# A change to a kernel

A Trainium2 kernel in Tile for eight cores. Each change is traced through the code before it is run; then its result is given, and at the end why.

## The inputs

From the reference program:

~~~python
D_MODEL = 1024
BATCH = 1
SEQ = 1024
DEPTH = 1
CHUNK = 64
Q_BLOCK = 128
MEM_LEN = 256
POOL_WIDTH = D_MODEL
POOL_WINDOWS = (2, 4, 8, 16)
POOL_GROUPS = len(POOL_WINDOWS)
POOL_GROUP_DIM = POOL_WIDTH // POOL_GROUPS
DIFF_HEADS = 8
DIFF_HEAD_DIM = 64
DIFF_WIDTH = DIFF_HEADS * 2 * DIFF_HEAD_DIM
LAMBDA_INIT_BASE = 0.8
LAMBDA_INIT_AMP = 0.6
LAMBDA_INIT_RATE = 0.3
REL_BUCKETS = 32
REL_MAX_DIST = 128
CROSS_HEADS = 4
CROSS_HEAD_DIM = D_MODEL // CROSS_HEADS
D_FF = 4 * D_MODEL
IN_WIDTH = POOL_WIDTH + 3 * DIFF_WIDTH
EPS = 1e-6
NEG_INF = -1e30
kernel_name = "hybrid_pool_diffattn_gated_encoder"
_drawn_inputs = setup_float32
def setup_float32(seed: int = 0) -> dict:
    key = jax.random.key(0)
    ks = jax.random.split(key, 32)
    f32 = jnp.float32
    def nrm(k, shape, fan_in):
        return jax.random.normal(k, shape, f32) * (fan_in ** -0.5)
    def gain(k, shape):
        return 1.0 + 0.05 * jax.random.normal(k, shape, f32)
    L = DEPTH
    return {
        "x": jax.random.normal(ks[0], (BATCH, SEQ, D_MODEL), f32),
        "mem": jax.random.normal(ks[1], (BATCH, MEM_LEN, D_MODEL), f32),
        "norm_mix_g": gain(ks[2], (L, D_MODEL)),
        "w_in": nrm(ks[3], (L, D_MODEL, IN_WIDTH), D_MODEL),
        "w_pool_group": nrm(ks[4], (L, POOL_GROUPS, POOL_GROUP_DIM, POOL_GROUP_DIM), POOL_GROUP_DIM),
        "pool_scale": gain(ks[5], (L, POOL_WIDTH)),
        "w_a_proj": nrm(ks[6], (L, POOL_WIDTH, D_MODEL), POOL_WIDTH),
        "lambda_q1": 0.1 * jax.random.normal(ks[7], (L, DIFF_HEAD_DIM), f32),
        "lambda_k1": 0.1 * jax.random.normal(ks[8], (L, DIFF_HEAD_DIM), f32),
        "lambda_q2": 0.1 * jax.random.normal(ks[9], (L, DIFF_HEAD_DIM), f32),
        "lambda_k2": 0.1 * jax.random.normal(ks[10], (L, DIFF_HEAD_DIM), f32),
        "subln_g": gain(ks[11], (L, 2 * DIFF_HEAD_DIM)),
        "rel_bias": 0.1 * jax.random.normal(ks[12], (REL_BUCKETS, DIFF_HEADS), f32),
        "w_b_proj": nrm(ks[13], (L, DIFF_WIDTH, D_MODEL), DIFF_WIDTH),
        "w_gate": nrm(ks[14], (L, D_MODEL, 2 * D_MODEL), D_MODEL),
        "b_gate": 0.01 * jax.random.normal(ks[15], (L, 2 * D_MODEL), f32),
        "w_out": nrm(ks[16], (L, D_MODEL, D_MODEL), D_MODEL),
        "norm_cross_g": gain(ks[17], (L, D_MODEL)),
        "norm_mem_g": gain(ks[18], (L, D_MODEL)),
        "w_cq": nrm(ks[19], (L, D_MODEL, D_MODEL), D_MODEL),
        "w_ckv": nrm(ks[20], (L, D_MODEL, 2 * D_MODEL), D_MODEL),
        "w_co": nrm(ks[21], (L, D_MODEL, D_MODEL), D_MODEL),
        "norm_mlp_g": gain(ks[22], (L, D_MODEL)),
        "w_ff1": nrm(ks[23], (L, D_MODEL, D_FF), D_MODEL),
        "w_ff2": nrm(ks[24], (L, D_FF, D_MODEL), D_FF),
        "final_norm_g": gain(ks[25], (D_MODEL,)),
    }
def setup_float32(seed=0):
    import zlib
    import numpy as np
    out = dict(_drawn_inputs(seed))
    spreads = {}
    factors = {'lambda_k1': 200.0,
     'lambda_q2': 8.0,
     'lambda_k2': 8.0,
     'subln_g': 2.698,
     'b_gate': 8.0,
     'norm_cross_g': 8.0,
     'norm_mem_g': 8.0,
     'lambda_q1': 64.0,
     'norm_mlp_g': 6.488}
    for name, (base, spread) in spreads.items():
        noise = np.random.default_rng([zlib.crc32(name.encode()), seed]).standard_normal(out[name].shape)
        drawn = base * np.exp(spread * noise) if base else spread * noise
        out[name] = __import__('jax').numpy.asarray(drawn.astype(out[name].dtype))
    for name, factor in factors.items():
        out[name] = (out[name] * factor).astype(out[name].dtype)
    return out
def setup_inputs():
    return {k: jnp.asarray(v).astype(jnp.bfloat16) for k, v in setup_float32(0).items()}
~~~

## The kernel

This version passes the check below. Parts that the changes do not touch are left out, as marked.

~~~python
import numpy as np
import concourse.bass as bass
from concourse import mybir
from concourse.replica_groups import get_cc_xor_peer_info
AX = ("core_a", "core_b", "hbm")
BF = mybir.dt.bfloat16
F16 = mybir.dt.float16
F32 = mybir.dt.float32
AF = mybir.ActivationFunctionType
ALU = mybir.AluOpType
XAX = mybir.AxisListType.X
EPS = 1e-6
# ... lines 13 to 53 left out
def kernel(tc, ins, outs):
    nc = tc.nc
    out = outs[0]
    V, S, T, P, SP = nc.vector, nc.scalar, nc.tensor, nc.gpsimd, nc.sync
    groups = [list(range(8))]
# ... lines 59 to 61 left out
    pid = nc.partition_id()
    x = ins["x"]
    w_in = ins["w_in"]
    def bcast(ap2d, n, parts=128):
        return bass.AP(ap2d.tensor, ap2d.offset, [[0, parts], [1, n]])
    def act(o, i, f=AF.Copy, **k):
        return S.activation(o, i, f, **k)
    def powr(o, ms, eps):
        act(o, ms, AF.Ln, bias=eps)
        act(o, o, AF.Exp, scale=-0.5)
    from contextlib import ExitStack
    es = ExitStack()
    with es:
        es.enter_context(tc.manual_schedule(engines={mybir.EngineType.SP}))
        W = es.enter_context(tc.sbuf_pool(name="W", bufs=6))
        K = es.enter_context(tc.sbuf_pool(name="K", bufs=1))
        dram = es.enter_context(tc.tile_pool(name="dram", bufs=1, space=bass.MemoryType.DRAM))
        S.preload_act_table_set("natural_log_exp_and_others")
        ident = K.tile([128, 128], F16, name="ident")
        identb = K.tile([128, 128], BF, name="identb")
        onesb = K.tile([128, 128], BF, name="onesb")
        V.memset(onesb[:], 1.0)
        epsc = K.tile([128, 1], F32, name="epsc")
        V.memset(epsc[:], EPS)
        rows = K.tile([64, 128], BF, name="rows")
        gT = K.tile([128, 64], F32, name="gT")
        xoT = K.tile([128, 8, 128], BF, name="xoT")
        poolA = K.tile([128, 8, 128], F16, name="poolA")
        gateA = K.tile([128, 16, 128], F16, name="gateA")
        oA = K.tile([128, 8, 128], F16, name="oA")
        gfB = K.tile([128, 1024], BF, name="gfB")
        pg = K.tile([128, 8, 256], BF, name="pg")
        tT = K.tile([128, 8, 128], F16, name="tT")
        ya = K.tile([128, 8, 128], F16, name="ya")
        xT = W.tile([128, 2, 8, 4, 128], F16, name="xT", tag="W")
        wa = W.tile([128, 8, 1024], BF, name="wa", tag="W")
        wb = W.tile([128, 8, 1024], BF, name="wb", tag="W")
        wo = W.tile([128, 8, 1024], BF, name="wo", tag="W")
        Ga = W.tile([128, 8, 8, 128], F16, name="Ga", tag="W")
        Va = W.tile([128, 8, 1024], F16, name="Va", tag="W")
        psS = es.enter_context(tc.psum_pool(name="psS", bufs=1))
        def mmt(shape=(128, 512), dt=F32):
            return psS.tile(list(shape), dt, name="mm", tag="mm", bufs=2)
        def dense_T(w, rhs, h):
            pt = mmt((128, 4, 128))
            for j in range(4):
                c0 = (h * 4 + j) * 128
                for d in range(8):
                    T.matmul(pt[:, j, :], lhsT=w[:, d, c0:c0 + 128], rhs=rhs[:, d, :], start=(d == 0), stop=(d == 7))
            return pt
        def load_ff1(j):
            SP.dma_start(f1[j][:], ins["w_ff1"][0, :, j * 1024:(j + 1) * 1024].rearrange("(t p) c -> p t c", p=128))
        with tc.sbuf_pool(name="A", bufs=1) as A:
            wst = A.tile([128, 4, 8, 128], BF, name="wst")
            wg = A.tile([128, 8, 256], BF, name="wg")
            wc = A.tile([128, 8, 768], BF, name="wc")
            wco = A.tile([128, 2, 1024], BF, name="wco")
            wcqT = A.tile([128, 2, 1024], BF, name="wcqT")
            xo = A.tile([128, 1024], BF, name="xo")
            mem = A.tile([128, 1024], BF, name="mem")
            xoN = A.tile([128, 8, 128], F16, name="xoN", tag="t1")
            mnT = A.tile([128, 8, 128], F16, name="mnT", tag="t2")
            ckT = A.tile([128, 2, 128], F16, name="ckT")
            cvT = A.tile([128, 2, 128], F16, name="cvT")
            Gr = A.tile([128, 8, 128], F16, name="Gr")
            Vr = A.tile([128, 1024], F16, name="Vr")
            pm = A.tile([128, 384], F16, name="pm")
            Bm = A.tile([128, 256], BF, name="Bm")
            qT = A.tile([128, 1024], F16, name="qT")
            kT = A.tile([128, 1024], F16, name="kT")
            vu = A.tile([128, 8, 256], F16, name="vu")
            gateT = A.tile([128, 8, 2, 128], F16, name="gateT")
            oS = A.tile([128, 8, 128], F16, name="oS")
            oSS = A.tile([128, 8], F32, name="oSS")
            ccs = ExitStack()
            cc = ccs.enter_context(tc.collective(replica_groups=groups, sems=7,
                                  shared_outs=[xT[:], poolA[:], gateA[:], oA[:], Ga[:], Va[:]]))
            def wslice(c):
                return w_in[0, :, bass.ds(pid * 128 + ((1, 2, 3, 0)[c] * 1024), 128)].rearrange("(t p) c -> p t c", p=128)
            def row_load(eng, i, nm):
                eng.dma_start(rows[i * 8:(i + 1) * 8, :], ins[nm][0, :].rearrange("(t p) -> t p", p=128))
            relb = A.tile([32, 1], BF, name="relb")
            ohs = A.tile([32, 512], F16, name="ohs")
            SP.dma_start(xo[:], x[0])
            S.dma_start(relb[:], ins["rel_bias"][:, :])
            S.dma_start(ohs[:], oh_c[:, :])
            S.dma_start(ident[:], id_c[:, :])
            row_load(S, 0, "norm_mix_g")
            P.memset(Bm[0:64, 192:256], -1e30)
            row_load(P, 3, "norm_mem_g")
            row_load(P, 2, "norm_cross_g")
            P.dma_start(rows[40:42, :], ins["b_gate"][0, :].rearrange("(t p) -> t p", p=128))
            P.dma_start(rows[42:43, :], ins["subln_g"][0:1, :])
            row_load(P, 1, "pool_scale")
            row_load(P, 4, "norm_mlp_g")
# ... lines 157 to 162 stand in the diff
            rbB = A.tile([32, 128], BF, name="rbB")
            V.tensor_copy(rbB[:], relb[:, 0:1].to_broadcast([32, 128]))
            T.matmul(fp[:], lhsT=rbB[:], rhs=ohs[:], start=True, stop=True)
            Fs = A.tile([128, 512], BF, name="Fs")
            V.tensor_copy(Fs[:], fp[:])
            fd = dram.tile([128, 512], BF, name="fd")
            S.dma_start(fd[:], Fs[:])
            fda = fd[:]
            def tok_norm(src, dstT, gcol, jk, name, on_act, sent=None):
                ss = A.tile([128, 2], F32, name=name + "s")
                if on_act:
                    act(jk, src[:], AF.Square, scale=1.0 / 32, accum_out=ss[:, 0:1])
                else:
                    V.scalar_tensor_tensor(jk, src[:], 1.0 / 1024, src[:], ALU.mult, ALU.mult, accum_out=ss[:, 0:1])
                powr(ss[:, 1:2], ss[:, 0:1], epsc[:, 0:1])
                xn = A.tile([128, 1024], F16, name="xn", tag="xn", bufs=2)
                V.tensor_scalar(xn[:], src[:], ss[:, 1:2], None, ALU.mult)
                for h in range(2):
                    pt = mmt((128, 4, 128), F16)
                    for d in range(4):
                        T.transpose(pt[:, d, :], xn[:, (h * 4 + d) * 128:(h * 4 + d + 1) * 128], ident[:])
                    V.tensor_tensor(dstT[:, h * 4:(h + 1) * 4, :], pt[:], gT[:, gcol + h * 4:gcol + h * 4 + 4].unsqueeze(2).to_broadcast([128, 4, 128]), ALU.mult)
                    if sent is not None:
                        sent(h)
            V.tensor_copy(identb[:], ident[:])
            rp = psS.tile([128, 8], BF, name="rp", tag="po")
            T.transpose(rp[:], rows[0:8, :], identb[0:8, 0:8])
            V.tensor_copy(gT[:, 0:8], rp[:])
            xinc = []
            def x_send(h):
                xinc.append(cc.remote_dma_broadcast_einops(xT[:, h].rearrange("p r t f -> p r (t f)"),
                                                           xoN[:, h * 4:(h + 1) * 4, :].rearrange("p t f -> p (t f)"),
                                                           remote_sem=cc.sems[5 + h], repeat="R p f -> S p R f"))
            tok_norm(xo, xoN, 0, wcqT[:, 0, :], "x", False, x_send)
            with tc.issue_after(cc.last_trigger.ins):
                P.memset(wc[0:1, 0, 256:257], 0.0)
            SP.dma_start(wc[:, :, 256:512], ins["w_ckv"][0, :, bass.ds(hh * 256 + 1024, 256)].rearrange("(t p) c -> p t c", p=128))
            for c in (2, 3):
                SP.dma_start(wst[:, c], wslice(c))
            S.dma_start(Bm[0:64, 0:192], bass.AP(fda.tensor, fda.offset + 127, [[511, 64], [1, 192]]))
            S.dma_start(Bm[64:128, :], bass.AP(fda.tensor, fda.offset + 127 + 64 * 511, [[511, 64], [1, 256]]))
            SP.dma_start(wc[:, :, 512:768], ins["w_cq"][0].rearrange("(t p) c -> p t c", p=128))
            SP.dma_start(wco[:], ins["w_co"][0].rearrange("(t p) c -> p t c", p=128))
            SP.dma_start(wg[:], ins["w_gate"][0].rearrange("(t p) c -> p t c", p=128))
            SP.dma_start(pg[:], ins["w_pool_group"][0].rearrange("g (t p) c -> p (g t) c", p=128))
            for w_, nm in ((wa, "w_a_proj"), (wb, "w_b_proj"), (wo, "w_out")):
                SP.dma_start(w_[:], ins[nm][0].rearrange("(t p) c -> p t c", p=128))
            SP.dma_start(gfB[:], bcast(ins["final_norm_g"][:], 1024))
            f1 = [W.tile([128, 8, 1024], BF, name="f1_0", tag="W")]
            load_ff1(0)
            for h in range(2):
                cc.wait_inc(cc.sems[5 + h], xinc[h], acquire=[xT[:, h]])
            rp2 = psS.tile([128, 64], BF, name="rp2", tag="po")
            T.transpose(rp2[:, 0:43], rows[0:43, :], identb[0:43, 0:43])
            V.tensor_copy(gT[:, 8:43], rp2[:, 8:43])
            V.tensor_scalar(gT[:, 16:24], gT[:, 16:24], 1.0 / 16.0, None, ALU.mult)
# ... lines 219 to 227 stand in the diff
                    for d in range(8):
                        T.matmul(pc[:, e, :], lhsT=wc[:, d, half * 256 + e * 128:half * 256 + (e + 1) * 128], rhs=mnT[:, d, :], start=(d == 0), stop=(d == 7))
                act((ckT, cvT)[half][:], pc[:, 0:2, :])
            def wcq_fill():
                for e in range(2):
                    pt = mmt((128, 1024), BF)
                    for d in range(8):
                        T.transpose(pt[:, d * 128:(d + 1) * 128], wc[:, d, 512 + e * 128:512 + (e + 1) * 128], identb[:])
                    act(wcqT[:, e, :], pt[:])
            def G_fill():
                for h in range(2):
                    pgm = mmt((128, 4, 128))
                    for d in range(4):
                        for e in range(2):
                            dd = h * 4 + d
                            T.matmul(pgm[:, d, :], lhsT=wcqT[:, e, dd * 128:(dd + 1) * 128], rhs=ckT[:, e, :], start=(e == 0), stop=(e == 1))
                    V.tensor_tensor(Gr[:, h * 4:(h + 1) * 4, :], pgm[:], gT[:, 16 + h * 4:20 + h * 4].unsqueeze(2).to_broadcast([128, 4, 128]), ALU.mult)
            def V_fill():
                for n in range(2):
                    pvm = mmt()
                    for e in range(2):
                        T.matmul(pvm[:], lhsT=cvT[:, e, :], rhs=wco[:, e, n * 512:(n + 1) * 512], start=(e == 0), stop=(e == 1))
                    act(Vr[:, n * 512:(n + 1) * 512], pvm[:])
            def G_send():
                incs[2] = cc.remote_dma_broadcast_einops(Ga[:].rearrange("p r t f -> p r (t f)"), Gr[:].rearrange("p t f -> p (t f)"),
                                                     remote_sem=cc.sems[2], repeat="R p f -> S p R f")
            def V_send():
                incs[3] = cc.remote_dma_broadcast_einops(Va[:], Vr[:], remote_sem=cc.sems[3], repeat="R p f -> S p R f")
            ckv_fill(0)
            def xo_fill():
                for h in range(2):
                    pt = mmt((128, 4, 128), BF)
                    for d in range(4):
                        T.transpose(pt[:, d, :], xo[:, (h * 4 + d) * 128:(h * 4 + d + 1) * 128], identb[:])
                    act(xoT[:, h * 4:(h + 1) * 4, :], pt[:])
            for hf in (1, 0):
                for c in range(2):
                    pq = mmt()
                    for d in range(8):
                        T.matmul(pq[:].rearrange("p (a b) -> p a b", a=4), lhsT=wst[:, c, d, :], rhs=xT[:, d // 4, hf * 4:(hf + 1) * 4, d % 4, :], start=(d == 0), stop=(d == 7))
                    if c == 0:
                        act(qT[:, hf * 512:(hf + 1) * 512], pq[:], scale=0.125)
                    else:
                        V.tensor_copy(kT[:, hf * 512:(hf + 1) * 512], pq[:])
            ls = A.tile([128, 8], F32, name="ls")
            lj = A.tile([128, 64], F32, name="lj")
            for i in range(2):
                V.tensor_tensor(lj[:], lv[:, 2 * i, :], lv[:, 2 * i + 1, :], ALU.mult)
                V.tensor_reduce(ls[:, i:i + 1], lj[:], XAX, ALU.add)
            act(ls[:, 2:4], ls[:, 0:2], AF.Exp)
            V.tensor_tensor(ls[:, 4:5], ls[:, 2:3], ls[:, 3:4], ALU.subtract)
            V.tensor_scalar(ls[:, 4:5], ls[:, 4:5], 0.2, None, ALU.add)
            V.scalar_tensor_tensor(ls[:, 5:6], ls[:, 4:5], -1.0, ls[:, 4:5], ALU.mult, ALU.max)
            V.tensor_scalar(ls[:, 5:6], ls[:, 5:6], 1.0, None, ALU.max)
            kap = A.tile([128, 4], F32, name="kap")
            V.reciprocal(kap[:, 0:1], ls[:, 5:6])
            V.scalar_tensor_tensor(kap[:, 1:2], ls[:, 4:5], -1.0, kap[:, 0:1], ALU.mult, ALU.mult)
            V.scalar_tensor_tensor(kap[:, 2:3], kap[:, 0:1], EPS, kap[:, 0:1], ALU.mult, ALU.mult)
            def vu_fill(t):
                pv = mmt((128, 2, 256))
                for j in range(2):
                    for d in range(8):
                        T.matmul(pv[:, j, :].rearrange("p (a c) -> p a c", a=2), lhsT=xT[:, d // 4, t + j, d % 4, :], rhs=wst[:, 2:4, d, :],
                                 start=(d == 0), stop=(d == 7))
                (act if t % 4 == 0 else V.tensor_copy)(vu[:, t:t + 2, :], pv[:])
            def pool_fill():
                for h in range(2):
                    pp = mmt((128, 4, 128))
                    for j in range(4):
                        i = h * 4 + j
                        T.matmul(pp[:, j, :], lhsT=vu[:, i, 128:256], rhs=pm[:, 128:256] if i == 0 else pm[:, 0:128], start=True, stop=(i == 0))
                        if i:
                            T.matmul(pp[:, j, :], lhsT=vu[:, i - 1, 128:256], rhs=pm[:, 256:384], start=False, stop=True)
                    act(poolT[:, h * 4:(h + 1) * 4, :], pp[:])
                incs[0] = cc.remote_dma_broadcast_einops(poolA[:], poolT[:], remote_sem=cc.sems[0], rearrange="R p S f -> S p R f")
            def gate_fill(j, hf):
                pgt = mmt()
                for d in range(8):
                    T.matmul(pgt[:].rearrange("p (a b) -> p a b", a=4), lhsT=wg[:, d, j * 128:(j + 1) * 128], rhs=xT[:, d // 4, hf * 4:(hf + 1) * 4, d % 4, :], start=(d == 0), stop=(d == 7))
                th = A.tile([128, 512], F32, name="th", bufs=2)
                V.tensor_scalar(th[:], pgt[:], gT[:, 40 + j:41 + j], -80.0, ALU.add, ALU.max)
                act(th[:], th[:], AF.Exp, scale=-1.0)
                act(th[:], th[:], AF.Ln, bias=1.0)
                act(gateT[:, hf * 4:(hf + 1) * 4, j, :], th[:].rearrange("p (a b) -> p a b", a=4), AF.Exp, scale=-1.0)
            def gate_send():
                incs[1] = cc.remote_dma_broadcast_einops(
                    gateA[:].rearrange("p (r j) f -> p r (j f)", j=2), gateT[:].rearrange("p s j f -> p s (j f)"),
                    remote_sem=cc.sems[1], rearrange="R p S f -> S p R f")
            st = {}
            incs = {}
            def arrive(i, t):
                cc.wait_inc(cc.sems[i], incs[i], acquire=[t[:]])
            poolT = A.tile([128, 8, 128], F16, name="poolT", tag="xn", bufs=2)
            oT = A.tile([128, 8, 128], F16, name="oT", tag="t1")
            def scores(i):
                L = 128 * (i + 1)
                mx = A.tile([128, 2], F32, name="mx", bufs=2)
                sm = A.tile([128, 2], F32, name="sm", bufs=2)
                ps_ = []
                for m in range(2):
                    sp = psS.tile([128, 1024], F32, name="sp", tag="sp", bufs=2)
                    lo = m * 64
                    b0 = max(0, L - 256)
                    for c0 in range(0, L, 512):
                        c1 = min(L, c0 + 512)
                        T.matmul(sp[:, c0:c1], lhsT=qT[lo:lo + 64, i * 128:(i + 1) * 128], rhs=kT[lo:lo + 64, c0:c1], start=True, stop=(c1 <= b0))
                    for blk in range(b0, L, 128):
                        o0 = 256 - (L - blk)
                        last = blk + 128 == L or (blk + 128) % 512 == 0
                        T.matmul(sp[:, blk:blk + 128], lhsT=identb[:], rhs=Bm[:, o0:o0 + 128], start=False, stop=last)
                    V.tensor_reduce(mx[:, m:m + 1], sp[:, 0:L], XAX, ALU.max, negate=True)
                    pp = A.tile([128, 1024], F16, name=f"p{m}", bufs=2)
                    act(pp[:, 0:L], sp[:, 0:L], AF.Exp, bias=mx[:, m:m + 1], accum_out=sm[:, m:m + 1])
                    ps_.append(pp)
                st[i] = (ps_, sm)
            def combine(i):
                L = 128 * (i + 1)
                pm_, sm = st[i]
                wv = A.tile([128, 2], F32, name="wv", bufs=2)
                V.reciprocal(wv[:], sm[:, 0:2])
                V.tensor_tensor(wv[:], wv[:], kap[:, 0:2], ALU.mult)
                aa = A.tile([128, 1024], F16, name="aa", bufs=2)
                V.tensor_scalar(pm_[1][:, 0:L], pm_[1][:, 0:L], wv[:, 1:2], None, ALU.mult)
                V.scalar_tensor_tensor(aa[:, 0:L], pm_[0][:, 0:L], wv[:, 0:1], pm_[1][:, 0:L], ALU.mult, ALU.add)
                at = psS.tile([128, 1024], F16, name="at", tag="at")
                for j in range(i + 1):
                    T.transpose(at[:, j * 128:(j + 1) * 128], aa[:, j * 128:(j + 1) * 128], ident[:])
                aT = A.tile([128, 1024], F16, name="aT", bufs=2)
                (act if i % 2 else V.tensor_copy)(aT[:, 0:L], at[:, 0:L])
                po = psS.tile([128, 512], F32, name="po", tag="po")
                for j in range(i + 1):
                    T.matmul(po[:, 0:128], lhsT=aT[:, j * 128:(j + 1) * 128], rhs=vu[:, j, 0:128], start=(j == 0), stop=(j == i))
                act(oS[:, i, :], po[:, 0:128], AF.Square, scale=128.0 ** -0.5, accum_out=oSS[:, i:i + 1])
                V.tensor_copy(oS[:, i, :], po[:, 0:128])
            def finish(lo):
                powr(oSS[:, lo:lo + 4], oSS[:, lo:lo + 4], kap[:, 2:3])
                on = A.tile([128, 4, 128], F16, name="on")
                V.tensor_tensor(on[:], oS[:, lo:lo + 4, :], oSS[:, lo:lo + 4].unsqueeze(2).to_broadcast([128, 4, 128]), ALU.mult)
                pt = mmt((128, 4, 128), F16)
                for j in range(4):
                    T.transpose(pt[:, j, :], on[:, j, :], ident[:])
                act(oT[:, lo:lo + 4, :], pt[:], scale=gT[:, 42:43])
            def group_fill():
                for h in range(2):
                    pt = mmt((128, 4, 128))
                    for j in range(4):
                        ct = h * 4 + j
                        g, dc = ct // 2, ct % 2
                        for c in range(2):
                            T.matmul(pt[:, j, :], lhsT=pg[:, 2 * g + c, dc * 128:(dc + 1) * 128], rhs=poolA[:, 2 * g + c, :], start=(c == 0), stop=(c == 1))
                    V.tensor_tensor(tT[:, h * 4:(h + 1) * 4, :], pt[:], gT[:, 8 + h * 4:12 + h * 4].unsqueeze(2).to_broadcast([128, 4, 128]), ALU.mult)
            def ya_fill(h):
                pt = dense_T(wa, tT, h)
                V.tensor_tensor(ya[:, h * 4:(h + 1) * 4, :], pt[:], gateA[:, h * 4:(h + 1) * 4, :], ALU.mult)
            scores(7)
            for t in range(0, 8, 2):
                vu_fill(t)
# ... lines 385 to 405 stand in the diff
            finish(4)
            group_fill()
            arrive(1, gateA)
            scores(2)
            combine(3)
# ... lines 411 to 425 stand in the diff
            load_ff1(1)
# ... lines 427 to 557 stand in the diff
~~~

## The check

Each version is built for the chip and then run in the instruction-level simulator with its race detector on. The run must end, and the outputs must be finite and agree with the reference within bounds. A version can fail by a data race, a semaphore race, a deadlock, NaN or inf, wrong values, a read of memory that it has not written, or a refusal by the build. The simulator fills memory that was never written with NaN and refuses most reads of bytes that still belong to an earlier tile. Tile gives a tile its slot at its first write; tiles of one tag take their slots in the order in which the code first writes them, while other ready work may be reordered; a deadlock over slots is found when the kernel is built.

## Change 1, to the kernel above

~~~diff
--- before.py
+++ after.py
@@ -157,6 +157,9 @@
             for c in (0, 1):
                 SP.dma_start(wst[:, c], wslice(c))
             SP.dma_start(mem[:], ins["mem"][0])
+            lv = A.tile([128, 4, 64], BF, name="lv")
+            for i, nm in enumerate(("lambda_q1", "lambda_k1", "lambda_q2", "lambda_k2")):
+                SP.dma_start(lv[:, i, :], bcast(ins[nm][0:1, :], 64))
             hh = pid // 2
             SP.dma_start(wc[:, :, 0:256], ins["w_ckv"][0, :, bass.ds(hh * 256, 256)].rearrange("(t p) c -> p t c", p=128))
             fp = psS.tile([128, 512], F32, name="fp", tag="po")
@@ -219,9 +222,6 @@
             V.tensor_scalar(gT[:, 42:43], gT[:, 42:43], 0.8, None, ALU.mult)
             tok_norm(mem, mnT, 24, wcqT[:, 1, :], "m", True)
             P.dma_start(pm[:], pm_c[bass.ds(pid * 128, 128), :])
-            lv = A.tile([128, 4, 64], BF, name="lv")
-            for i, nm in enumerate(("lambda_q1", "lambda_k1", "lambda_q2", "lambda_k2")):
-                P.dma_start(lv[:, i, :], bcast(ins[nm][0:1, :], 64))
             def ckv_fill(half):
                 pc = mmt((128, 4, 128))
                 for e in range(2):
@@ -385,21 +385,21 @@
             scores(6)
             combine(7)
             pool_fill()
+            gate_fill(0, 0)
+            gate_fill(0, 1)
+            scores(5)
+            combine(6)
+            gate_fill(1, 0)
+            gate_fill(1, 1)
+            gate_send()
+            scores(4)
+            combine(5)
             ckv_fill(1)
             wcq_fill()
-            scores(5)
-            combine(6)
             G_fill()
             V_fill()
             G_send()
             V_send()
-            gate_fill(0, 0)
-            gate_fill(0, 1)
-            scores(4)
-            combine(5)
-            gate_fill(1, 0)
-            gate_fill(1, 1)
-            gate_send()
             arrive(0, poolA)
             scores(3)
             combine(4)
@@ -411,15 +411,15 @@
             xo_fill()
             scores(1)
             combine(2)
-            ya_fill(0)
             scores(0)
             combine(1)
-            ya_fill(1)
+            ya_fill(0)
             combine(0)
             finish(0)
             arrive(2, Ga)
             arrive(3, Va)
             inc = cc.remote_dma_broadcast_einops(oA[:], oT[:], remote_sem=cc.sems[4], rearrange="R p S f -> S p R f")
+            ya_fill(1)
             f1.append(W.tile([128, 8, 1024], BF, name="f1_1", tag="W"))
             with tc.issue_after(cc.last_trigger.ins):
                 P.memset(f1[1][0:1, 0, 0:1], 0.0)
@@ -427,131 +427,169 @@
             cc.wait_inc(cc.sems[4], inc, acquire=[oA[:]])
             ccs.close()
         with tc.sbuf_pool(name="B", bufs=1, reuse_waits="tile") as B:
-            hnm = B.tile([128, 1024], F16, name="hnm")
+            hx = B.tile([128, 513], F32, name="hx")
+            hnm = B.tile([128, 513], F32, name="hnm")
+            own = hx[:, 0:512].bitcast(F16).rearrange("p (t f) -> p t f", t=8)
+            mate = hnm[:, 0:512].bitcast(F16).rearrange("p (t f) -> p t f", t=8)
+            rsq = hx[:, 512:513]
+            rsm = hnm[:, 512:513]
             frec = B.tile([128, 1024], F16, name="frec")
-            oall = B.tile([128, 8, 1024], BF, name="oall")
-            P.memset(oall[:], 0.0)
-            cc2 = es.enter_context(tc.collective(replica_groups=groups, sems=3, shared_outs=[hnm[:], frec[:], oall[:]]))
+            uall = B.tile([128, 8, 2, 512], F16, name="uall")
+            rsall = B.tile([128, 8, 1], F32, name="rsall")
+            P.memset(uall[:], 0.0)
+            P.memset(rsall[:], 0.0)
+            cc2 = es.enter_context(tc.collective(replica_groups=groups, sems=5, shared_outs=[hnm[:], frec[:], uall[:], rsall[:]]))
+            PE_ = [mybir.EngineType.Pool]
             def to_mate(dst, src, sem):
-                for arm in tc.SwitchCoreId([mybir.EngineType.Pool], n=128):
+                for arm in tc.SwitchCoreId(PE_, n=128):
                     p = get_cc_xor_peer_info(arm.logical, 1)
                     cc2.remote_dma(dst, src, remote_sem=sem, pid=p.peer_pid, routing_id=p.peer_routing_id, dma_engine_mask=p.peer_dma_mask)
                     n = bin(p.peer_dma_mask).count("1")
                 cc2.wait_inc(sem, n, acquire=[dst])
+            def to_first(dst, src, sem):
+                for arm in tc.SwitchCoreId(PE_, n=128):
+                    r = arm.logical % 8
+                    if r:
+                        p = get_cc_xor_peer_info(arm.logical, r)
+                        cc2.remote_dma(dst(r), src, remote_sem=sem, pid=p.peer_pid, routing_id=p.peer_routing_id, dma_engine_mask=p.peer_dma_mask)
+                    else:
+                        P.tensor_copy(dst(0), src)
+            def first_arrives(tiles_sems):
+                nopt = B.tile([1, 1], F32, name="nopt", bufs=2)
+                for arm in tc.SwitchCoreId(PE_, n=128):
+                    if arm.logical % 8:
+                        P.memset(nopt[:], 0.0)
+                    else:
+                        tot = sum(bin(get_cc_xor_peer_info(arm.logical + q, q).peer_dma_mask).count("1") for q in range(1, 8))
+                        for t, sem in tiles_sems:
+                            cc2.wait_inc(sem, tot, acquire=[t])
             f2 = []
             def load_ff2(j):
                 t = W.tile([128, 8, 1024], BF, name=f"f2_{j}", tag="W")
                 SP.dma_start(t[:], ins["w_ff2"][0, j * 1024:(j + 1) * 1024, :].rearrange("(t p) c -> p t c", p=128))
                 f2.append(t)
+            def dense_O(w, rhs, h):
+                pt = mmt((128, 4, 128))
+                for dh in range(2):
+                    for j in range(4):
+                        c0 = (h * 4 + j) * 128
+                        for d in range(dh * 4, dh * 4 + 4):
+                            T.matmul(pt[:, j, :], lhsT=w[:, d, c0:c0 + 128], rhs=rhs[:, d, :], start=(j == 0 and d == 0), stop=(j == 3 and d == 7))
+                return pt
             mT = B.tile([128, 8, 128], F16, name="mT")
-            mt = B.tile([128, 8, 128], F32, name="mt")
+            mt = B.tile([128, 8, 128], F16, name="mt")
             for h in range(2):
                 pt = dense_T(wb, oA, h)
+                for q in range(2):
+                    sl = slice(h * 4 + q * 2, h * 4 + q * 2 + 2)
+                    V.tensor_tensor(mt[:, sl, :], pt[:, q * 2:q * 2 + 2, :], gateA[:, 8 + sl.start:8 + sl.stop, :], ALU.mult)
+                    V.tensor_tensor(mT[:, sl, :], mt[:, sl, :], ya[:, sl, :], ALU.add)
+            load_ff2(0)
+            h1 = B.tile([128, 8, 128], F16, name="h1")
+            sq = B.tile([128, 8, 128], BF, name="sq")
+            for h in range(2):
+                pt = dense_O(wo, mT, h)
                 sl = slice(h * 4, (h + 1) * 4)
-                V.tensor_tensor(mt[:, sl, :], pt[:], gateA[:, 8 + h * 4:12 + h * 4, :], ALU.mult)
-                V.tensor_tensor(mT[:, sl, :], mt[:, sl, :], ya[:, sl, :], ALU.add)
-            load_ff2(0)
-            def norm_T(hT, name, gcol=None):
-                sq = B.tile([128, 8, 128], BF, name=name + "sq", tag="sq")
-                hn = B.tile([128, 8, 128], F16, name=name)
-                rb = B.tile([128, 128], F32, name=name + "rb", tag="rb")
+                V.tensor_tensor(h1[:, sl, :], pt[:], xoT[:, sl, :], ALU.add)
+                act(sq[:, sl, :], h1[:, sl, :], AF.Square)
+            load_ff2(1)
+            def mean_sq(sq, out, p):
                 ps = psS.tile([128, 512], F32, name="ps", tag="po")
-                for h in range(2):
-                    act(sq[:, h * 4:(h + 1) * 4, :], hT[:, h * 4:(h + 1) * 4, :], AF.Square)
                 for d in range(8):
-                    T.matmul(ps[:, 0:128], lhsT=onesb[:], rhs=sq[:, d, :], start=(d == 0), stop=(d == 7))
-                act(rb[:], ps[:, 0:128], AF.Ln, scale=1.0 / 1024, bias=epsc[:, 0:1])
-                act(rb[:], rb[:], AF.Exp, scale=-0.5)
-                for d in range(8):
-                    if gcol is None:
-                        V.tensor_tensor(hn[:, d, :], hT[:, d, :], rb[:], ALU.mult)
-                    else:
-                        V.scalar_tensor_tensor(hn[:, d, :], hT[:, d, :], gT[:, gcol + d:gcol + d + 1], rb[:], ALU.mult, ALU.mult)
-                return hn
-            h1 = B.tile([128, 8, 128], F32, name="h1")
-            for h in range(2):
-                pt = dense_T(wo, mT, h)
-                V.tensor_tensor(h1[:, h * 4:(h + 1) * 4, :], pt[:], xoT[:, h * 4:(h + 1) * 4, :], ALU.add)
-            load_ff2(1)
-            hn1 = norm_T(h1, "hn1")
-            sc = psS.tile([128, 1024], F32, name="sp", tag="sp", bufs=2)
-            for n in range(2):
-                for d in range(8):
-                    T.matmul(sc[:, n * 512:(n + 1) * 512].rearrange("p (r f) -> p r f", r=4), lhsT=hn1[:, d, :], rhs=Ga[:, n * 4:(n + 1) * 4, d, :], start=(d == 0), stop=(d == 7))
+                    T.matmul(ps[:, 0:1], lhsT=sq[:, d, :], rhs=onesb[:, 0:1], start=(d == 0), stop=(d == 7))
+                act(out, ps[:, 0:1], AF.Ln, scale=1.0 / 1024, bias=epsc[:, 0:1])
+                act(out, out, AF.Exp, scale=p)
+            rs1 = B.tile([128, 1], F32, name="rs1")
             cmx = B.tile([128, 4], F32, name="cmx")
             csm = B.tile([128, 4], F32, name="csm")
             cp = B.tile([128, 1024], F16, name="cp")
             pT = B.tile([128, 8, 128], F16, name="pT")
-            V.tensor_reduce(cmx[:], sc[:].rearrange("p (h m) -> p h m", h=4), XAX, ALU.max)
-            V.tensor_scalar(cmx[:], cmx[:], -1.0, None, ALU.mult)
-            for h in range(4):
-                act(cp[:, h * 256:(h + 1) * 256], sc[:, h * 256:(h + 1) * 256], AF.Exp, bias=cmx[:, h:h + 1], accum_out=csm[:, h:h + 1])
-            V.reciprocal(csm[:], csm[:])
-            for h in range(4):
-                V.tensor_scalar(cp[:, h * 256:(h + 1) * 256], cp[:, h * 256:(h + 1) * 256], csm[:, h:h + 1], None, ALU.mult)
-            for h in range(2):
+            sc = psS.tile([128, 1024], F32, name="sp", tag="sp", bufs=2)
+            for n in range(2):
+                for d in range(8):
+                    T.matmul(sc[:, n * 512:(n + 1) * 512].rearrange("p (r f) -> p r f", r=4), lhsT=h1[:, d, :], rhs=Ga[:, n * 4:(n + 1) * 4, d, :], start=(d == 0), stop=(d == 7))
+                if n == 0:
+                    mean_sq(sq, rs1[:], -0.5)
+                hs = slice(n * 2, n * 2 + 2)
+                V.tensor_reduce(cmx[:, hs], sc[:, n * 512:(n + 1) * 512].rearrange("p (h m) -> p h m", h=2), XAX, ALU.max, negate=True)
+                V.tensor_scalar(cmx[:, hs], cmx[:, hs], rs1[:, 0:1], None, ALU.mult)
+                for h in range(n * 2, n * 2 + 2):
+                    act(cp[:, h * 256:(h + 1) * 256], sc[:, h * 256:(h + 1) * 256], AF.Exp, bias=cmx[:, h:h + 1], scale=rs1[:, 0:1], accum_out=csm[:, h:h + 1])
+                V.reciprocal(csm[:, hs], csm[:, hs])
+                for h in range(n * 2, n * 2 + 2):
+                    V.tensor_scalar(cp[:, h * 256:(h + 1) * 256], cp[:, h * 256:(h + 1) * 256], csm[:, h:h + 1], None, ALU.mult)
                 pt = mmt((128, 4, 128), F16)
                 for j in range(4):
-                    T.transpose(pt[:, j, :], cp[:, (h * 4 + j) * 128:(h * 4 + j + 1) * 128], ident[:])
-                act(pT[:, h * 4:(h + 1) * 4, :], pt[:])
-            h2 = B.tile([128, 8, 128], F32, name="h2")
-            h2h = B.tile([128, 8, 128], F16, name="h2h")
-            for h in range(2):
-                pt = dense_T(Va, pT, h)
-                sl = slice(h * 4, (h + 1) * 4)
-                V.tensor_tensor(h2[:, sl, :], pt[:], h1[:, sl, :], ALU.add)
-            V.tensor_copy(h2h[:], h2[:])
-            hn2 = norm_T(h2, "hn2", 32)
-            to_mate(hnm[:], hn2[:].rearrange("p t f -> p (t f)"), cc2.sems[0])
+                    T.transpose(pt[:, j, :], cp[:, (n * 4 + j) * 128:(n * 4 + j + 1) * 128], ident[:])
+                act(pT[:, n * 4:n * 4 + 2, :], pt[:, 0:2, :])
+                V.tensor_copy(pT[:, n * 4 + 2:n * 4 + 4, :], pt[:, 2:4, :])
+            vo = psS.tile([128, 8, 128], F32, name="vo", tag="sp", bufs=2)
+            for kh in range(2):
+                for j in range(8):
+                    for k in range(kh * 4, kh * 4 + 4):
+                        T.matmul(vo[:, j, :], lhsT=Va[:, k, j * 128:(j + 1) * 128], rhs=pT[:, k, :], start=(k == 0 and j % 4 == 0), stop=(k == 7 and j % 4 == 3))
+            h2 = B.tile([128, 8, 128], F16, name="h2")
+            sq2 = B.tile([128, 8, 128], BF, name="sq2", tag="sq")
+            for q in range(4):
+                sl = slice(q * 2, q * 2 + 2)
+                V.tensor_tensor(h2[:, sl, :], vo[:, sl, :], h1[:, sl, :], ALU.add)
+                for d in (q * 2, q * 2 + 1):
+                    V.tensor_scalar(own[:, d, :], h2[:, d, :], gT[:, 32 + d:33 + d], None, ALU.mult)
+                act(sq2[:, sl, :], h2[:, sl, :], AF.Square)
             fT = B.tile([128, 2, 16, 128], BF, name="fT")
             fo = [psS.tile([128, 1024], F32, name="sp", tag="sp", bufs=2) for _ in range(2)]
-            def ff1(who, rhs):
-                for b in range(4):
-                    pt = mmt((128, 4, 128))
-                    w = f1[b // 2]
-                    for j in range(4):
-                        c0 = ((b % 2) * 4 + j) * 128
-                        for d in range(8):
-                            T.matmul(pt[:, j, :], lhsT=w[:, d, c0:c0 + 128], rhs=rhs[:, d * 128:(d + 1) * 128], start=(d == 0), stop=(d == 7))
-                    rl = B.tile([128, 4, 128], BF, name="rl", bufs=2)
-                    act(rl[:], pt[:], AF.Relu)
-                    V.tensor_tensor(fT[:, who, b * 4:(b + 1) * 4, :], rl[:], rl[:], ALU.mult)
-            def ff2(who, k0, k1, start, stop):
-                for n in range(2):
-                    for k in range(k0, k1):
-                        T.matmul(fo[who][:, n * 512:(n + 1) * 512], lhsT=fT[:, who, k, :], rhs=f2[k // 8][:, k % 8, n * 512:(n + 1) * 512],
-                                 start=(start and k == k0), stop=(stop and k == k1 - 1))
-            ff1(0, hn2[:].rearrange("p t f -> p (t f)"))
-            ff1(1, hnm[:])
-            ff2(0, 0, 4, True, False)
-            ff2(1, 0, 16, True, True)
+            def ff1(who, rhs, b):
+                pt = dense_O(f1[b // 2], rhs, b % 2)
+                rl = B.tile([128, 4, 128], BF, name="rl", bufs=2)
+                act(rl[:], pt[:], AF.Relu)
+                V.tensor_tensor(fT[:, who, b * 4:(b + 1) * 4, :], rl[:], rl[:], ALU.mult)
+            def ff2(who, n, k0, k1):
+                for k in range(k0, k1):
+                    T.matmul(fo[who][:, n * 512:(n + 1) * 512], lhsT=fT[:, who, k, :], rhs=f2[k // 8][:, k % 8, n * 512:(n + 1) * 512],
+                             start=(k == 0), stop=(k == 15))
+            ff1(0, own, 0)
+            mean_sq(sq2, rsq, -1.0)
+            to_mate(hnm[:], hx[:], cc2.sems[0])
+            for b in (1, 2, 3):
+                ff1(0, own, b)
+            h2t = B.tile([128, 1024], F16, name="h2t")
+            tp = psS.tile([128, 1024], F16, name="at", tag="at")
+            for d in range(8):
+                T.transpose(tp[:, d * 128:(d + 1) * 128], h2[:, d, :], ident[:])
+            V.tensor_copy(h2t[:], tp[:])
+            for b in range(4):
+                ff1(1, mate, b)
+            for n in range(2):
+                ff2(0, n, 0, 4)
             fpart = B.tile([128, 1024], F16, name="fpart")
-            act(fpart[:, 0:512], fo[1][:, 0:512])
-            V.tensor_copy(fpart[:, 512:1024], fo[1][:, 512:1024])
+            for n in range(2):
+                ff2(1, n, 0, 16)
+                V.tensor_scalar(fpart[:, n * 512:(n + 1) * 512], fo[1][:, n * 512:(n + 1) * 512], rsm[:, 0:1], None, ALU.mult)
             to_mate(frec[:], fpart[:], cc2.sems[1])
+            h2f = B.tile([128, 1024], F16, name="h2f")
+            V.tensor_tensor(h2f[:], h2t[:], frec[:], ALU.add)
+            fs = B.tile([128, 4], F32, name="fs")
+            fj = B.tile([128, 512], BF, name="fj")
+            hf = B.tile([128, 2, 512], F16, name="hf")
+            u = [B.tile([128, 512], F16, name=f"u{n}") for n in range(2)]
             for n in range(2):
-                for d in range(4):
-                    c0 = (n * 4 + d) * 128
-                    T.matmul(fo[0][:, c0:c0 + 128], lhsT=h2h[:, n * 4 + d, :], rhs=ident[:], start=False, stop=False)
-            ff2(0, 4, 16, False, False)
-            for n in range(2):
-                T.matmul(fo[0][:, n * 512:(n + 1) * 512], lhsT=ident[:], rhs=frec[:, n * 512:(n + 1) * 512], start=False, stop=True)
-            fs = B.tile([128, 4], F32, name="fs")
-            fj = B.tile([128, 1024], BF, name="fj", tag="sq")
-            for n in range(2):
-                act(fj[:, n * 512:(n + 1) * 512], fo[0][:, n * 512:(n + 1) * 512], AF.Square, scale=1.0 / 32, accum_out=fs[:, n:n + 1])
+                ff2(0, n, 4, 16)
+                sl = slice(n * 512, (n + 1) * 512)
+                V.scalar_tensor_tensor(hf[:, n, :], fo[0][:, sl], rsq[:, 0:1], h2f[:, sl], ALU.mult, ALU.add)
+                act(fj[:], hf[:, n, :], AF.Square, scale=1.0 / 32, accum_out=fs[:, n:n + 1])
+                V.tensor_tensor(u[n][:], hf[:, n, :], gfB[:, sl], ALU.mult)
+                if n == 0:
+                    to_first(lambda r: uall[:, r, 0, :], u[0][:], cc2.sems[2])
             V.tensor_tensor(fs[:, 2:3], fs[:, 0:1], fs[:, 1:2], ALU.add)
             act(fs[:, 3:4], fs[:, 2:3], AF.Ln, bias=epsc[:, 0:1])
             act(fs[:, 3:4], fs[:, 3:4], AF.Exp, scale=-0.5)
-            ob = B.tile([128, 1024], BF, name="ob")
-            V.scalar_tensor_tensor(ob[:], fo[0][:], fs[:, 3:4], gfB[:], ALU.mult, ALU.mult)
-            for arm in tc.SwitchCoreId([mybir.EngineType.Pool], n=128):
-                r = arm.logical % 8
-                if r:
-                    p = get_cc_xor_peer_info(arm.logical, r)
-                    cc2.remote_dma(oall[:, r, :], ob[:], remote_sem=cc2.sems[2], pid=p.peer_pid, routing_id=p.peer_routing_id, dma_engine_mask=p.peer_dma_mask)
-                else:
-                    P.tensor_copy(oall[:, 0, :], ob[:])
-                    tot = sum(bin(get_cc_xor_peer_info(arm.logical + q, q).peer_dma_mask).count("1") for q in range(1, 8))
-                    cc2.wait_inc(cc2.sems[2], tot, acquire=[oall[:]])
-            SP.dma_start(out=out[0].rearrange("(r p) f -> p r f", p=128), in_=oall[:])
+            to_first(lambda r: rsall[:, r, :], fs[:, 3:4], cc2.sems[3])
+            to_first(lambda r: uall[:, r, 1, :], u[1][:], cc2.sems[4])
+            oall = B.tile([128, 8, 2, 512], BF, name="oall")
+            outr = out[0].rearrange("(r p) (n f) -> p r n f", p=128, n=2)
+            for n in range(2):
+                first_arrives([(uall[:, :, 0, :], cc2.sems[2]), (rsall[:], cc2.sems[3])] if n == 0 else [(uall[:, :, 1, :], cc2.sems[4])])
+                for h in range(2):
+                    for r in range(h * 4, h * 4 + 4):
+                        V.tensor_scalar(oall[:, r, n, :], uall[:, r, n, :], rsall[:, r, :], None, ALU.mult)
+                    SP.dma_start(out=outr[:, h * 4:h * 4 + 4, n, :], in_=oall[:, h * 4:h * 4 + 4, n, :])
~~~

### Trace

1. Hunks in the diff's order.
 - `lv` and its four loads move from the `P` queue to `SP`, between `mem` and the first `wc` load.
 - The gate fills and `gate_send` move ahead of `ckv_fill(1)`, `wcq_fill`, `G_fill` and `V_fill` (tag `mm`, `cc.sems[1..3]`).
 - `ya_fill(0)` moves behind `combine(1)`; `ya_fill(1)` moves behind the `oA` broadcast.
 - Pool B is rewritten: `hx`/`hnm` as 513 fp32 with fp16 views, `uall`, `rsall`, five semaphores, `to_first`, `first_arrives`, `dense_O`, per-half cross attention, `vo`, deferred norms, and output in halves.

2. `lv`. `bcast(ins[nm][0:1, :], 64)` gives 128 partitions of 64 values into `lv[:, i, :]`, i = 0..3, so every byte is written before `lj` reads pairs (0,1) and (2,3). The loads need no slot held by an earlier tag, so no slot wait blocks SP there.

3. Could the reordered exchanges cross? All cores run one program and issue sends 0, 1, 2, 3 before `arrive(0, poolA)`. Each has its own semaphore, and `incs[1]` is set before `arrive(1, gateA)`. `ckv_fill(1)` still precedes `G_fill`/`V_fill`, which read `ckT`, `cvT` and `wcqT`. Closed by the send order.

4. `ya_fill(1)` and tag `W`. Six slots hold `xT, wa, wb, wo, Ga, Va`; `f1_0` needs `xT` free, `f1_1` then needs `wa`. The last reader of `wa` is `ya_fill(1)`, written before `P.memset(f1[1][0:1, 0, 0:1], 0.0)`. Its inputs are `tT` and `gateA`, both earlier, so PE does not need `oA`. Pool waits for that memset, then for `cc.sems[4]`, whose sends have already been issued. No cycle.

5. `dense_O`. `pt` is 4×128 fp32, one 2 KiB bank. Trip dh=0, j=0, d=0 has `start`, clearing the bank's bits; j=1, d=0 has no start, finds clear bits and overwrites; dh=1, d=4 for j=0 finds set bits and adds; j=3, d=7 stops. Can a later start erase a partial? There is only one per bank. Could j=1 be queued before j=0? Both write one bank of one tile, where Tile gives two TensorE instructions queue order, and matmuls start and complete in program order on TensorE. The Trainium skill (PSUM — Partial Sum Buffer) describes this form: start only on the first matmul of the bank, groups on disjoint columns.

6. `vo` is 8×128 fp32, two banks. Starts fall at k=0, j=0 (bank 0) and j=4 (bank 1); for kh=1, j=5, k=4 the bit is set and it adds. Stops fall at k=7, j=3 and j=7. Tag `sp` has two slots written in order `sc, vo, fo[0], fo[1]`; `fo[0]` follows `sc`'s readers and `fo[1]` follows `vo`'s. With `mm` 2, `sp` 4, `at` 1 and `po` 1, the banks are eight.

7. Cross attention halves. n=0 writes `sc[:, 0:512]`, n=1 the next bank. `negate=True` gives −max of raw scores; multiplying by positive `rs1` gives the bias, and `act(..., scale=rs1)` computes exp(rs1·(s−max)). `rs1` comes from `mean_sq` in the n=0 trip, before its use. `lhsT=sq[:, d, :]` against one column of ones puts token sums on token partitions, as the per-row scalars require. fp16 `h1` loses the same relative precision as the former fp16 `hn1`.

8. `act(pT..., pt[:, 0:2, :])` and `V.tensor_copy(..., pt[:, 2:4, :])` read one bank from two engines. Would that collide? Tile adds an order between two engines on one bank, so they run in turn.

9. Deferred norm. `own` is h2·g without the reciprocal root; relu squared scales by its square, and `mean_sq(sq2, rsq, -1.0)` yields 1/(ms+eps), exactly that square. `fpart` is multiplied by `rsm`, the mate's column, on the mate's token rows; `hf` uses `rsq` for `fo[0]` and adds `h2t + frec`. The algebra agrees.
 Magnitudes stay far from the fp16 limit: `own` is h2 times about 6.5, and products stay in fp32 or bf16 until scaled.

10. Bytes of `hx`. `hx[:, 0:512].bitcast(F16)` covers 1024 halves, written by d = 0..7; column 512 is written by `mean_sq` before `to_mate(hnm[:], hx[:], ...)`. All 2052 bytes are written. `hnm` is acquired whole before `mate` and `rsm`.

11. `fo[0]`: k=0..3 for both halves with start at k=0, then k=4..15 without. Between them only `fo[1]`, `mm`, `at` and `po` banks see starts. `f2[0]` and `f2[1]` cover k//8 = 0, 1. `tp` takes the `at` slot, fp16 in and out, matching the transpose rule.

12. Semaphores. `cc2.sems[0..4]` serve mate, mate, u0, rs, u1. On core 0 each of 2, 3, 4 has one wait for the sum over seven senders, so no other transfer can fill it. Could Pool on core 0 wait before sending what others need? `first_arrives` acquires `uall`/`rsall` after local `P.tensor_copy` into them, and those follow `frec`, hence the `to_mate` send. No deadlock.

13. First reads of `uall`. Slots r=1..7 arrive remotely, r=0 by copy; V reads `uall[:, r, 0, :]` after acquisition of sems 2 and 3. Late u1 traffic lands at `uall[:, r, 1, :]`, a disjoint 1 KiB. On other cores, both buffers were zeroed, so zero times zero is finite. Both memsets precede the `shared_outs` collective that exposes the bytes, so no peer write should precede them.

14. `rsall` receives 4 bytes per partition from each peer, adjacent across peers. The Trainium skill (DMA: Bandwidth & Descriptors) says transfers below 512 B do a read-modify-write; it does not say neighbouring bytes are lost, and the bytes named are disjoint. It remains a small doubt.

15. `nopt` is first written inside an arm and never read; two slots, two calls. The arm that waits writes nothing. The printed lines show no reader that could meet unwritten data.

16. Operands and space. GpSimd touches only SBUF; every `accum_out` is fp32; scalar pointers are fp32 `[128,1]`; the output DMA casts nothing, since `oall` is bf16. B sums to roughly 75 KiB, below A's roughly 90 KiB of released space.

17. Weighing: no fault survived. The riskiest access is V's read of `uall`/`rsall` beside incoming u1 data, closed by `first_arrives` with separate semaphores and disjoint halves. Residual doubt lies in the one-arm acquisition and `nopt`. The forecast is a pass.

Verdict before the run: it passes the check (chance of passing: 77 in 100).

### Result

The version passed the check.

## Why change 1 passed

A near version produced NaN or inf:

~~~text
concourse.bass_interp.WorkerFailure: Worker process crashed during simulation: 2 (exit code 1), 3 (exit code 1), 5 (exit code 1), 7 (exit code 1)
Worker 2 raised bass_rust.NonfiniteError: hx_988 has 5 nan elements, 0.003807261208576998%
(The other workers' errors are in this exception's `raised`, and on stderr.)
~~~

From that version to this one:

~~~diff
--- before.py
+++ after.py
@@ -428,6 +428,10 @@
             ccs.close()
         with tc.sbuf_pool(name="B", bufs=1, reuse_waits="tile") as B:
-            hx = B.tile([128, 1026], F16, name="hx")
-            hnm = B.tile([128, 1026], F16, name="hnm")
+            hx = B.tile([128, 513], F32, name="hx")
+            hnm = B.tile([128, 513], F32, name="hnm")
+            own = hx[:, 0:512].bitcast(F16).rearrange("p (t f) -> p t f", t=8)
+            mate = hnm[:, 0:512].bitcast(F16).rearrange("p (t f) -> p t f", t=8)
+            rsq = hx[:, 512:513]
+            rsm = hnm[:, 512:513]
             frec = B.tile([128, 1024], F16, name="frec")
             uall = B.tile([128, 8, 2, 512], F16, name="uall")
@@ -531,8 +535,6 @@
                 V.tensor_tensor(h2[:, sl, :], vo[:, sl, :], h1[:, sl, :], ALU.add)
                 for d in (q * 2, q * 2 + 1):
-                    V.tensor_scalar(hx[:, d * 128:(d + 1) * 128], h2[:, d, :], gT[:, 32 + d:33 + d], None, ALU.mult)
+                    V.tensor_scalar(own[:, d, :], h2[:, d, :], gT[:, 32 + d:33 + d], None, ALU.mult)
                 act(sq2[:, sl, :], h2[:, sl, :], AF.Square)
-            rsq = hx[:, 1024:1026].bitcast(F32)
-            rsm = hnm[:, 1024:1026].bitcast(F32)
             fT = B.tile([128, 2, 16, 128], BF, name="fT")
             fo = [psS.tile([128, 1024], F32, name="sp", tag="sp", bufs=2) for _ in range(2)]
@@ -546,6 +548,4 @@
                     T.matmul(fo[who][:, n * 512:(n + 1) * 512], lhsT=fT[:, who, k, :], rhs=f2[k // 8][:, k % 8, n * 512:(n + 1) * 512],
                              start=(k == 0), stop=(k == 15))
-            own = hx[:, 0:1024].rearrange("p (t f) -> p t f", t=8)
-            mate = hnm[:, 0:1024].rearrange("p (t f) -> p t f", t=8)
             ff1(0, own, 0)
             mean_sq(sq2, rsq, -1.0)
~~~

The easiest place to break is the message buffer `hx`, which carries fp16 activations and one fp32 scale in a single `to_mate(hnm[:], hx[:], cc2.sems[0])`. The near version declared `hx = B.tile([128, 1026], F16, name="hx")` and stored the scale through `rsq = hx[:, 1024:1026].bitcast(F32)`. Its message counts 5 NaN elements at 0.003807261208576998%: 5 / 131328, and 131328 = 128 × 1026, so the buffer was judged as fp16. The fp32 low half is arbitrary mantissa; as fp16 its five exponent bits are all ones about once in 32, roughly 4 of 128 partitions. The flagged read is likely the send of `hx[:]`; the message does not name the instruction.

Here `hx = B.tile([128, 513], F32, name="hx")` makes column 512 a real fp32 through `rsq = hx[:, 512:513]`, and the activations are the fp16 view `own`. A word of two finite fp16 values cannot be an fp32 NaN or inf: that needs eight exponent bits set, which include all five of the upper fp16's exponent. So every word passes.

The deciding rule is a finiteness check in the dtype of the view through which the buffer is read; for the send of `hx[:]`, which takes no bitcast, that is the declared type, as the message's count shows. The arithmetic was sound in both; a same-type copy should move the bits unchanged on a chip (not run).

The trace in hindsight. The forecast was right, but no step reached the deciding point. Step 10 came nearest: it counted 2052 bytes and 1024 halves correctly, yet never asked how those bytes read in the tile's own dtype.

Step 4 is loose at "Pool waits for that memset, then for `cc.sems[4]`": by default `cc.wait_inc` itself executes nothing and holds no engine; later accesses to `oA` wait. Its slot order is inferred.

Step 13's "no peer write should precede them" is a guess about `shared_outs`. The pass settles steps 14 and 15's doubts for the simulator only. Step 17 ranked the `uall`/`rsall` read riskiest, while the near run shows `hx` mattered.

To carry over. When one buffer carries values of two dtypes through `bitcast`, check that each word is finite in the dtype of every view through which it is read; a whole-buffer read without a bitcast, such as the send of `hx[:]`, uses the declared dtype. Two finite fp16 values in an fp32 word are safe; the low half of an fp32 value read as fp16 is not.
